# A change to a kernel

A Trainium2 kernel in raw Bass. Each change is traced through the code before it is run; then its result is given, and at the end why.

## The inputs

From the reference program:

~~~python
D_MODEL = 1024
BATCH = 1
SEQ = 1024
DEPTH = 1
CHUNK = 64
N_MEM = 256
EPS = 1e-6
GDN_HEADS = 4
GDN_DK = 128
GDN_DV = 128
CONV_K = 4
DSA_HEADS = 8
DSA_HD = 64
IDX_HEADS = 16
IDX_HD = 64
TOPK_MAX = 256
XA_HEADS = 4
XA_HD = 128
D_FF = ((8 * D_MODEL + 3 * 256 - 1) // (3 * 256)) * 256
GDN_KEY_DIM = GDN_HEADS * GDN_DK
GDN_VAL_DIM = GDN_HEADS * GDN_DV
GDN_CONV_CH = 2 * GDN_KEY_DIM + GDN_VAL_DIM
DSA_DIM = DSA_HEADS * DSA_HD
IDX_Q_DIM = IDX_HEADS * IDX_HD
IN_SPLITS = (GDN_CONV_CH, GDN_VAL_DIM, GDN_HEADS, GDN_HEADS,
             DSA_DIM, DSA_DIM, DSA_DIM, IDX_Q_DIM, IDX_HD, IDX_HEADS)
D_IN = GDN_CONV_CH + GDN_VAL_DIM + 2 * GDN_HEADS + 3 * DSA_DIM + IDX_Q_DIM + IDX_HD + IDX_HEADS
D_MIX = GDN_VAL_DIM + DSA_DIM
XA_DIM = XA_HEADS * XA_HD
kernel_name = "hybrid_gdn_dsa_memxattn_block"
_drawn_inputs = setup_inputs
def setup_inputs(seed: int = 0) -> dict:
    key = jax.random.key(seed)
    ks = jax.random.split(key, 24)
    f32 = jnp.float32
    def dense(k, fan_in, fan_out):
        return jax.random.normal(k, (DEPTH, fan_in, fan_out), f32) * fan_in ** -0.5
    def gain(k, n):
        return 1.0 + 0.02 * jax.random.normal(k, (DEPTH, n), f32)
    x = jax.random.normal(ks[0], (BATCH, SEQ, D_MODEL), f32)
    mem = jax.random.normal(ks[1], (BATCH, N_MEM, D_MODEL), f32)
    dt = jnp.exp(jax.random.uniform(ks[6], (DEPTH, GDN_HEADS), f32, np.log(1e-3), np.log(1e-1)))
    return {
        "x": x,
        "mem": mem,
        "g_mix": gain(ks[2], D_MODEL),
        "w_in": dense(ks[3], D_MODEL, D_IN),
        "conv_w": jax.random.normal(ks[4], (DEPTH, CONV_K, GDN_CONV_CH), f32) * CONV_K ** -0.5,
        "a_log": jnp.log(jax.random.uniform(ks[5], (DEPTH, GDN_HEADS), f32, 1.0, 16.0)),
        "dt_bias": dt + jnp.log(-jnp.expm1(-dt)),
        "g_gdn_out": gain(ks[7], GDN_DV),
        "g_q_dsa": gain(ks[8], DSA_HD),
        "g_k_dsa": gain(ks[9], DSA_HD),
        "w_out": dense(ks[10], D_MIX, D_MODEL),
        "g_xattn": gain(ks[11], D_MODEL),
        "g_mem": gain(ks[12], D_MODEL),
        "w_xq": dense(ks[13], D_MODEL, XA_DIM),
        "w_xkv": dense(ks[14], D_MODEL, 2 * XA_DIM),
        "g_xq": gain(ks[15], XA_HD),
        "g_xk": gain(ks[16], XA_HD),
        "w_xo": dense(ks[17], XA_DIM, D_MODEL),
        "g_ffn": gain(ks[18], D_MODEL),
        "w_gu": dense(ks[19], D_MODEL, 2 * D_FF),
        "w_down": dense(ks[20], D_FF, D_MODEL),
    }
def setup_inputs(seed=0):
    import zlib
    import numpy as np
    out = dict(_drawn_inputs(seed))
    spreads = {}
    factors = {'g_gdn_out': 6.555,
     'g_q_dsa': 8.0,
     'g_k_dsa': 8.0,
     'g_xattn': 8.0,
     'g_mem': 8.0,
     'g_xq': 8.0,
     'g_xk': 8.0,
     'g_ffn': 4.264}
    for name, (base, spread) in spreads.items():
        noise = np.random.default_rng([zlib.crc32(name.encode()), seed]).standard_normal(out[name].shape)
        drawn = base * np.exp(spread * noise) if base else spread * noise
        out[name] = __import__('jax').numpy.asarray(drawn.astype(out[name].dtype))
    for name, factor in factors.items():
        out[name] = (out[name] * factor).astype(out[name].dtype)
    return out
~~~

## The kernel

This version passes the check below. Parts that the changes do not touch are left out, as marked.

~~~python
from contextlib import ExitStack
import concourse.bass as bass
from concourse import mybir
F32 = mybir.dt.float32
F32R = mybir.dt.float32r
ALU = mybir.AluOpType
ACT = mybir.ActivationFunctionType
AX = mybir.AxisListType.X
P = 128
SEQ, D, N_MEM = 1024, 1024, 256
CHUNK = 64
KT = D // P
TT = SEQ // P
# ... lines 14 to 17 left out
SH, SD = 8, 64
# ... lines 19 to 31 left out
RING = 3
class Steps:
    def __init__(self, sem, names):
        self.sem, self.names, self.n = sem, list(names), 0
        self.at = {x: i + 1 for i, x in enumerate(self.names)}
# ... lines 37 to 43 left out
    def wait(self, eng, name, rnd=0):
# ... lines 45 to 47 left out
def build_layer(nc, x, mem, g_mix, w_in, conv_w, a_log, dt_bias, g_gdn_out, g_q_dsa, g_k_dsa, w_out,
                g_xattn, g_mem, w_xq, w_xkv, g_xq, g_xk, w_xo, g_ffn, w_gu, w_down, out):
    ctx = ExitStack()
    with ctx:
        base = (nc.sbuf_base + 63) // 64 * 64
        def at(name, shape, kb, dt=F32):
            return nc.alloc_sbuf_tensor_at(name, shape, dt, offset=base + int(kb * KB))
        def sem(name):
            return ctx.enter_context(nc.semaphore(name))
# ... lines 57 to 59 left out
        z_dram = nc.dram_tensor("z_spill", (GH, P, SEQ), F32, kind="Internal").ap()
        kv_dram = nc.dram_tensor("kv_spill", (P, 2 * 4 * N_MEM), F32, kind="Internal").ap()
        d_dram = nc.dram_tensor("dsa_spill", (12, P, SEQ), F32, kind="Internal").ap()
# ... lines 63 to 101 left out
        WR = at("WR", [P, RING, 1024], 20)
        WS = at("WS", [P, RING, 2, 1024], 32, F32R)
        HS = at("HS", [P, 2, KT, SEQ], 56, F32R)
        X = at("X", [P, TT, D], 120)
# ... lines 106 to 131 left out
        S = at("S", [P, 2, BANK], 116)
        yA = at("yA", [P, 4, SEQ], 186)
        Sl = at("Sl", [P, BANK], 202)
        vn = at("vn", [P, BANK], 204)
        zS = at("zS", [P, 4, SEQ], 152)
        qD = at("qD", [P, 4, SEQ], 100)
        kD = at("kD", [P, 4, SEQ], 136)
        sqh = at("sqh", [P, 2, BANK], 96)
        sdH = at("sdH", [P, BANK], 56)
        rsH = at("rsH", [P, BANK], 58)
        vraw = at("vraw", [P, 4, SEQ], 186)
        yB = at("yB", [P, 4, SEQ], 152)
# ... lines 144 to 149 stand in the diff
        kr = at("kr", [P, 4, N_MEM], 194)
        vr = at("vr", [P, 4, N_MEM], 198)
        gM = at("gM", [P, D], 202)
        sqk = at("sqk", [P, 4, N_MEM], 176)
        kv0 = at("kv0", [P, 2, 4 * N_MEM], 140)
        kvX = at("kvX", [P, 2, 4 * N_MEM], 192)
        qX = at("qX", [P, 4, SEQ], 168)
        sqx = at("sqx", [P, 4, SEQ], 152)
        Pb = at("Pb", [P, 2, 4 * N_MEM], 72)
        PTx = at("PTx", [P, 4, 2, BANK], 104)
# ... lines 160 to 174 left out
        N_OUT = len(units)
        units += [w_out0[k * P:(k + 1) * P, :] for k in range(8)]
        N_KV = len(units)
        units += [cols_of(w_xq0, a * P) for a in range(4)]
        N_XO = len(units)
        units += [w_xo0[k * P:(k + 1) * P, :] for k in range(4)]
        N_FF = len(units)
        PER = 6
        assert PER % RING == 0
        ups, pairs, freed = {}, {}, []
# ... lines 185 to 191 stand in the diff
        UPS_FF, PAIRS_FF = len(ups), len(pairs)
        landed = [sem(f"w_landed{i}") for i in range(RING)]
        landed_at, have = [], [0] * RING
        for n in range(N_FF):
            have[n % RING] += 32 if n == 0 else 16
            landed_at.append(have[n % RING])
        w_hi = sem("w_hi")
# ... lines 199 to 204 stand in the diff
        x_in = [sem(f"x_in{i}") for i in range(4)]
        row_in = sem("row_in")
        gB_in = sem("gB_in")
        met = sem("met")
        meetings = [0, 0, 0]
        def meet(i, eng):
            meetings[i] += 1
            eng.drain().then_inc(met, 1)
            eng.wait_ge(met, 3 * meetings[i])
        a_chain, d_chain, p_chain = sem("act_chain"), sem("dve_chain"), sem("pool_chain")
# ... lines 215 to 219 left out
        class Norm:
            def __init__(self, tag, X, n, dst, ready, nb=4):
                self.X, self.n, self.dst, self.ready, self.nb = X, n, dst, ready, nb
# ... lines 223 to 230 left out
        def norm_act(act, m, after=None):
            def evac(t):
                for j in range(2):
                    act.wait_ge(m.tr, 2 * t + j + 1)
                    act.activation(dst_of(m, 0, t, j), blocks(m.bank(t, j)), ACT.Copy).then_inc(m.hi, 1)
            for t in range(m.n):
# ... lines 237 to 239 left out
                act.activation(junk[:, t % 2, :], m.X[:, t, :], ACT.Square,
# ... lines 241 to 246 left out
                if after:
                    after(t)
            evac(m.n - 1)
        def norm_dve_lo(dve, m, t):
            for j in range(2):
                dve.wait_ge(m.hi, 2 * t + j + 1)
                dve.tensor_tensor(dst_of(m, 1, t, j), blocks(m.bank(t, j)),
                                  dst_of(m, 0, t, j).bitcast(F32), ALU.subtract).then_inc(m.lo, 1)
        def norm_dve_tile(dve, m, t, g_count):
# ... lines 256 to 262 left out
            dve.scalar_tensor_tensor(xn[:, t % 2, :], m.X[:, t, :], rs[:, t:t + 1], gB[:, :],
# ... lines 264 to 282 left out
        def up_pe(pe, n, src, width, ncol=P, between=None):
# ... lines 284 to 287 left out
            for half, (c, w) in enumerate(chunks(width)):
                acc = ps[0:ncol, 2 * (m % 2) + half, 0:w]
                for k in range(KT):
                    hi, lo = (WS[:, n % RING, s, k * ncol:(k + 1) * ncol] for s in (0, 1))
                    pe.matmul(acc, lo, src[:, 0, k, c:c + w], start=(k == 0), stop=False)
                    pe.matmul(acc, hi, src[:, 1, k, c:c + w], start=False, stop=False)
                    mm = pe.matmul(acc, hi, src[:, 0, k, c:c + w], start=False, stop=(k == KT - 1))
                    if between and half * KT + k + 1 < HALVES * KT:
                        between(half * KT + k)
            mm.then_inc(unit_done, 1)
        def up_bank(n, half):
            return ps[:, 2 * (ups[n] % 2) + half, :]
        def down_pe(pe, slots, split, blk, lhs, ready, after=None):
            for r in range(4):
                for s in range(2):
                    if r == 0:
                        pe.wait_ge(w_split, split - 1 + s)
                    if r % 2 == 0:
# ... lines 306 to 311 stand in the diff
                        xhi, xlo = lhs(s, t)
                        acc = ps[:, 4 + q, :]
                        pe.matmul(acc, xlo, whi, start=(s == 0), stop=False)
                        pe.matmul(acc, xhi, wlo, start=False, stop=False)
# ... lines 316 to 328 stand in the diff
                if after and h:
                    after(t)
        small_ev = sem("small_evac")
        wba_tr, wba_ev = sem("wba_tr"), sem("wba_ev")
        qi_hi = sem("qi_hi")
        qi_lo = sem("qi_lo")
        dots_out, relu_out, acc_out = sem("dots_out"), sem("relu_out"), sem("score_acc")
        entries = [(a, j, t, c, w) for a in range(8) for j in range(2) for t in range(TT) if (t + 1) * P > TOPK
                   for c, w in chunks((t + 1) * P)]
        PER_A = len(entries) // 8
# ... lines 339 to 344 left out
        norm1 = Norm("n1", X, TT, HS, lambda e, t: e.wait_ge(x_in[t // 2], 16), 2)
# ... lines 346 to 350 left out
        norm2 = Norm("n2", X, TT, HS, lambda e, t: e.wait_ge(down_add, 16 * 3 + 2 * t + 2), 2)
        norm3 = Norm("n3", X, TT, HS, lambda e, t: e.wait_ge(down_add, 16 * 5 + 2 * t + 2), 2)
# ... lines 353 to 362 left out
        gl = steps("gdn_pool", ["gM", "gU", "bM", "A", "Q", "X0", "T0"] + [f"X{s}" for s in LV])
# ... lines 364 to 376 left out
        lg, Lw, ex, rcp, nrm = (sem("dsa_" + x) for x in ("lg", "L", "exp", "r", "norm"))
        ptr, pta, ptd, pvd, dyb = (sem("dsa_" + x) for x in ("ptr", "pt_act", "pt_dve", "pv", "y"))
        duos = [(t, a) for q in range(TT // 2) for a in range(SH // 2) for t in (q, TT - 1 - q)]
        pt0 = [0]
        for t, a in duos:
            pt0.append(pt0[-1] + 2 * len(chunks((t + 1) * P)))
        def pt_banks(i):
            t = duos[i][0]
            per = chunks((t + 1) * P)
            return [(pt0[i] + hp * len(per) + k, hp, c, w) for hp in range(2) for k, (c, w) in enumerate(per)]
        def pt_bank(m):
            return (4, 5, 7)[m % 3]
        def pt_free(eng, m):
            if m % 2 == 0:
                eng.wait_ge(pta, m // 2 + 1)
# ... lines 392 to 398 stand in the diff
        x0p = steps("xq_pe", [f"st{u}" for u in range(4)])
        x0a = steps("xq_act", [f"sq{u}" for u in range(4)] + ["sd"])
        x0d = steps("xq_dve", ["rs"])
        x_max = sem("xa_rawmax")
        xlg, xmx, xex, xr, xpn, xptr, xpte = (sem("xa_" + x) for x in ("lg", "max", "exp", "r", "pn", "ptr", "pt"))
        xo_, xohi, xolo = sem("xa_o"), sem("xa_ohi"), sem("xa_olo")
        f_sil, f_prod, f_hi, f_lo = sem("ff_silu"), sem("ff_prod"), sem("ff_hi"), sem("ff_lo")
        f_half = sem("ff_half")
        out_sem = sem("out_stored")
        def bc(ap, shape):
# ... lines 409 to 415 left out
        def gdn_order(prep, scan_v, scan_s, dsa):
            for part in PREP:
                prep(0, part)
            for c in range(SEQ // CHUNK):
                parts = PREP[4 * (c % 4):4 * (c % 4) + 4] if c // 4 < 3 else []
                scan_v(c)
                for part in parts[:2]:
                    prep(c // 4 + 1, part)
                if 2 * (c - 12) in DSA_PARTS:
                    dsa(*DSA_PARTS[2 * (c - 12)])
                scan_s(c)
                for part in parts[2:]:
# ... lines 428 to 434 stand in the diff
            def load(n, view=None, split_at=None):
                if n >= RING:
                    sp.wait_ge(w_split, n + 1 - RING)
                slot = n % RING
                if n == 0:
                    for c, w, d in ((C_IK, 80, 0), (C_B, 8, 80)):
                        sp.dma_start(WR[:, 0, 0:KT * N_SMALL].rearrange("p (k c) -> p k c", c=N_SMALL)[:, :, d:d + w],
                                     cols_of(w_in0, c, w)).then_inc(landed[0], 16)
                elif N_OUT <= n < N_KV or n >= N_XO:
                    sp.dma_start(WR[:, slot, :], units[n]).then_inc(landed[slot], 16)
                else:
                    sp.dma_start(WR[:, slot, :].rearrange("p (k c) -> p k c", c=P), units[n]).then_inc(landed[slot], 16)
            xv = x[0].rearrange("(t p) d -> p t d", p=P)
# ... lines 448 to 454 left out
            for i in range(4):
                sp.dma_start(X[:, 2 * i:2 * i + 2, :], xv[:, 2 * i:2 * i + 2, :]).then_inc(x_in[i], 16)
# ... lines 457 to 466 left out
            for n in range(RING):
# ... lines 468 to 470 left out
            for n in range(RING, RING + 2):
# ... lines 472 to 475 left out
            for n in range(RING + 2, N_OUT + 2 * RING):
                load(n)
            sp.wait_ge(kv_out, 16)
            for s in spilled:
                sp.wait_ge(s, 16 * 8)
            sp.wait_ge(met, 3 * MEET_MIX)
            back = d_dram.rearrange("(i u) p c -> i p u c", u=4)
            sp.dma_start(vraw[:, :, :], back[2]).then_inc(qk_in[2], 16)
            gp.wait(sp, "w1", 3)
            sp.dma_start(kD[:, :, :], back[1]).then_inc(qk_in[1], 16)
            sp.dma_start(qD[:, :, :], back[0]).then_inc(qk_in[0], 16)
# ... lines 487 to 495 stand in the diff
            sp.wait_ge(norm2.xn, TT)
            sp.dma_start(gB[:, :], g_ffn[0:1, :].to_broadcast([P, D])).then_inc(gB_in, 16)
            for n in range(N_KV + 2 * RING, N_FF):
                load(n)
            with sp.Fori(0, FFG) as g:
                for j in range(PER):
                    slot = (N_FF + j) % RING
                    sp.wait_ge(w_split, g * PER + (N_FF + j + 1 - RING))
                    if j < 4:
                        c = g * 256 + (j // 2) * P + (j % 2) * D_FF
# ... lines 506 to 509 left out
            for t in range(TT):
                sp.wait_ge(down_add, 16 * (PAIRS_FF + FFG - 1) + 2 * t + 2)
                sp.dma_start(out[0, t * P:(t + 1) * P, :], X[:, t, :]).then_inc(out_sem, 16)
            sp.wait_ge(out_sem, 16 * TT)
        @block.gpsimd
        def _(pool):
# ... lines 516 to 530 left out
            step(pool.memset(Ublk[:, :], 1.0))
            pool.drain().then_inc(consts, 1)
            def split(n_split, slot, land, free, cols):
                pool.wait_ge(landed[slot], land)
                if free is not None:
                    pool.wait_ge(free[0], free[1])
                hi, lo, w = WS[:, slot, 0, 0:cols], WS[:, slot, 1, 0:cols], WR[:, slot, 0:cols]
                pool.tensor_tensor(hi, w, bc(zero1[:, 0:1], [P, cols]), ALU.add).then_inc(w_hi, 1)
                pool.wait_ge(w_hi, n_split + 1)
                pool.tensor_tensor(lo, w, hi.bitcast(F32), ALU.subtract).then_inc(w_split, 1)
            def split_of(n):
# ... lines 542 to 548 stand in the diff
            select(Ublk[:, :], [[1, P]], 0, -1)
            step(pool.memset(Ublk[0:CHUNK, CHUNK:P], 0.0))
            select(Mblk[:, :], [[-1, P]], -1, 1)
            step(pool.memset(Mblk[CHUNK:P, 0:CHUNK], 0.0))
            step(pool.memset(onesw[:, 31:32], 1.0))
            pool.memset(half_ones[0:CHUNK, 0:P], 1.0)
            pool.memset(half_ones[CHUNK:P, P:2 * P], 1.0)
            pool.memset(blkw[0:CHUNK, 30:31], 1.0)
            pool.memset(blkw[CHUNK:P, 31:32], 1.0)
            for r in (0, CHUNK):
                rows = slice(r, r + CHUNK)
                for dst, src in ((Us, Ublk), (Ms, Mblk), (I64, ident)):
                    pool.tensor_copy(dst[rows, :], src[rows, r:r + CHUNK])
# ... lines 562 to 571 left out
            for n in range(RING, N_OUT + RING):
# ... lines 573 to 577 left out
            def prep(b, part):
                B = b % 2
                if part == "in":
# ... lines 581 to 585 left out
                    for dst, by, m, name in ((gMU[:, 0, :], gdec, Ms, "gM"), (gMU[:, 1, :], gdec, Us, "gU"),
                                             (Xm[:, :], beta, Ms, "bM")):
                        if b == 0 and name == "gM":
                            pool.wait_ge(met, 3 * MEET_MIX)
                        gl.mark(pool.tensor_tensor(v8(dst), bc(by[:, 8 * b:8 * b + 8].unsqueeze(2), [P, 8, CHUNK]),
                                                   mask_of(m[:, :]), ALU.mult), name, b)
                elif part == "mask":
# ... lines 593 to 600 left out
                    gl.mark(pool.tensor_tensor(v8(Tm[:, :]), mask_of(I64[:, :]), v8(Xm[:, :]), ALU.subtract), "T0", b)
                elif part[0] == "z" or part == "decay":
# ... lines 603 to 609 left out
                    gl.mark(pool.tensor_tensor(v8(gam[:, s % 2, :]), v8(Am[:, :]),
                                               mask_of(Lev[:, s * CHUNK:(s + 1) * CHUNK]), ALU.mult), f"X{s}", b)
# ... lines 612 to 620 left out
            for i, (t, a) in enumerate(duos):
                for hp in range(2):
                    j = 2 * i + hp
                    pool.wait_ge(rcp, j + 1)
                    p = L[:, i % 3, hp, 0:(t + 1) * P]
                    pool.tensor_tensor(p, p, bc(sm8[:, 16 + j % 8:17 + j % 8], [P, (t + 1) * P]), ALU.mult).then_inc(nrm, 1)
            for n in range(N_OUT + RING, N_FF):
                split_of(n)
            land0 = [have[i] for i in range(RING)]
            with pool.Fori(0, FFG) as g:
                for j in range(PER):
                    slot = (N_FF + j) % RING
# ... lines 633 to 639 stand in the diff
                    split(g * PER + (N_FF + j), slot, g * 32 + (have[slot] + 16 * (1 + j // RING)), free, 1024)
        def tap(u, k):
            return cols_t[:, k * 12 + u:k * 12 + u + 1]
        gO, gK, gXQ, gXK, gXKQ = (cols_t[:, c:c + 1] for c in (48, 50, 54, 52, 55))
        def wcol(c0, n):
            return wba[:, :].rearrange("p (t c) -> p t c", c=24)[:, :, c0:c0 + n]
        def th(t, c0=0):
            return t[:, c0:c0 + 32].rearrange("p (t h) -> p t h", h=4)
        def rows_of(c):
            r0 = CHUNK * (c % 2)
            return c // 4, slice(r0, r0 + CHUNK), r0, 4 * ((c % 4) // 2)
        @block.tensor
        def _(pe):
# ... lines 653 to 660 left out
            for a in range(8):
# ... lines 662 to 666 left out
                for k in range(KT):
                    mm = pe.matmul(ps[:, 4 + a % 4, 0:N_MEM], KW[:, a % 2, k * P:(k + 1) * P], MT[:, k, :],
                                   start=(k == 0), stop=(k == KT - 1))
                mm.then_inc(kv_done, 1)
            pe.wait_ge(norm1.lo, 2 * TT)
            up_pe(pe, 0, HS, SEQ, N_SMALL)
# ... lines 673 to 683 left out
            up_pe(pe, 1, HS, SEQ)
# ... lines 685 to 698 left out
            up_pe(pe, 2, HS, SEQ)
# ... lines 700 to 702 left out
            for a in range(8):
# ... lines 704 to 713 left out
                steps_k = HALVES * KT - 1
# ... lines 715 to 717 left out
                up_pe(pe, a + 3, HS, SEQ, between=between)
            for u in range(2, 12):
                up_pe(pe, N_QKV + u, HS, SEQ)
# ... lines 721 to 726 left out
            for v in range(16):
                up_pe(pe, N_Z + v, HS, SEQ)
# ... lines 729 to 748 left out
            meet(0, pe)
# ... lines 750 to 755 left out
            def prep(b, part):
                B = b % 2
                if part == "in":
# ... lines 759 to 761 left out
                    for src, b0 in ((4, 0), (8, 2)):
                        for tl in range(2):
                            tok = slice((2 * b + tl) * P, (2 * b + tl + 1) * P)
                            for h in range(4):
                                mm = pe.transpose(ps[:, b0 + tl, h * P:(h + 1) * P], QKV[:, src + h, tok], ident[:, :])
                            gp.mark(mm, ("k" if src == 4 else "v") + str(tl), b)
                elif part == "gq":
                    gd.wait(pe, "kd1", b)
                    def gq(bank, src):
                        def fn(ul, par, r):
                            c0 = (2 * b + ul // 4) * P + par * CHUNK
                            c = slice(c0, c0 + CHUNK)
                            return pe.matmul(ps[r, bank, ul * CHUNK:(ul + 1) * CHUNK], QKV[:, 4 + ul % 4, c],
                                             QKV[:, src + ul % 4, c], start=True, stop=True)
# ... lines 776 to 782 left out
                elif part == "decay":
# ... lines 784 to 790 left out
                elif part == "x0":
# ... lines 792 to 795 left out
                elif part[0] in "yz":
# ... lines 797 to 801 left out
                    if part[0] == "y":
                        gl.wait(pe, f"X{s}", b)
# ... lines 804 to 812 left out
                elif part == "w":
# ... lines 814 to 861 left out
            def dsa(part, e0, e1):
                for e in range(e0, e1):
                    u, src, half = half_unit(e)
# ... lines 865 to 870 left out
                    elif part == "bc":
# ... lines 872 to 880 left out
            meet(0, pe)
# ... lines 882 to 895 left out
            meet(0, pe)
            def logits(i):
                t, a = duos[i]
# ... lines 899 to 901 left out
                for k, (c, w) in enumerate(per):
                    for hp in range(2):
# ... lines 904 to 906 left out
                        if k == len(per) - 1:
                            mm.then_inc(lg, 1)
# ... lines 909 to 917 left out
            def values(i):
                t, a = duos[i]
                for m in (pt0[i + 1] - 2, pt0[i + 1] - 1):
                    pt_free(pe, m)
                if i % 4 == 0 and i:
                    pe.wait_ge(dyb, i // 4)
# ... lines 924 to 927 left out
                        mm = pe.matmul(ps[SD * hp:SD * (hp + 1), 6, y], vtok[:, k, h * SD:(h + 1) * SD],
                                       PT[:, i % 2, hp, k * P:(k + 1) * P], start=(k == 0), stop=(k == t))
                mm.then_inc(pvd, 1)
            N = len(duos)
            logits(0)
            logits(1)
            for i in range(N):
                if i + 2 < N:
                    logits(i + 2)
                probs_tr(i)
# ... lines 938 to 944 stand in the diff
                        norm_pe_tile(pe, m, t)
                return after
            def norm_after(m):
                for t in range(5, TT):
                    norm_pe_tile(pe, m, t)
                pe.wait_ge(m.lo, 2 * TT)
# ... lines 951 to 957 stand in the diff
                x0a.wait(pe, f"sq{u}")
                for t in range(TT):
                    mm = pe.matmul(ps[:, 4, u * TT + t:u * TT + t + 1], sqx[:, u, t * P:(t + 1) * P],
                                   ones1[:, 0:1], start=True, stop=True)
                x0p.mark(mm, f"st{u}")
            for u in range(4):
                up_pe(pe, N_KV + u, HS, SEQ)
                if u:
                    xq_sums(u - 1)
            pe.wait_ge(up_freed, ups[N_XO - 1] + 1)
# ... lines 968 to 978 left out
            for t in range(TT):
# ... lines 980 to 991 left out
                if t % 4 == 3:
                    g = t // 4
                    pe.wait_ge(xpte, 2 * t + 2)
                    for h in range(4):
                        i = 4 * g + h
                        if i >= 2:
                            pe.wait_ge(xolo, i - 1)
                        for mt in range(2):
                            mm = pe.matmul(ps[:, 6 + i % 2, :], kvX[:, 1, mt * BANK + h * P:mt * BANK + (h + 1) * P], PTx[:, h, mt, :],
                                           start=(mt == 0), stop=(mt == 1))
# ... lines 1002 to 1014 stand in the diff
                    pe.wait_ge(w_split, g * PER + (N_FF + j + 1))
                    if j % 2 == 0:
                        pe.wait_ge(f_sil, g * 4 + (2 * (j // 2) + 1))
                    else:
                        pe.wait_ge(f_prod, g * 4 + (2 * (j // 2) + 1))
                    for half in range(HALVES):
                        c = slice(half * BANK, (half + 1) * BANK)
                        for k in range(KT):
                            hi, lo = (WS[:, slot, s, k * P:(k + 1) * P] for s in (0, 1))
                            pe.matmul(ps[:, b0 + half, :], lo, HS[:, 0, k, c], start=(k == 0), stop=False)
                            pe.matmul(ps[:, b0 + half, :], hi, HS[:, 1, k, c], start=False, stop=False)
                            mm = pe.matmul(ps[:, b0 + half, :], hi, HS[:, 0, k, c], start=False, stop=(k == KT - 1))
                        mm.then_inc(f_half, 1)
                down_pe(pe, [(N_FF + 4) % RING, (N_FF + 5) % RING], g * PER + (N_FF + 6), g * 16 + 16 * PAIRS_FF,
# ... lines 1029 to 1031 left out
        def _(act):
# ... lines 1033 to 1041 left out
            def mem_act(t):
                if t == 0:
                    for i in range(4):
                        act.wait_ge(nm_tr, i + 1)
                        act.activation(MT[:, 4 * (i % 2):4 * (i % 2) + 4, (i // 2) * P:(i // 2 + 1) * P], blocks(4 + i),
                                       ACT.Copy).then_inc(nm_ev, 1)
                if t >= 2:
                    kv_act(t - 2)
            def kv_act(a):
                act.wait_ge(kv_done, a + 1)
                act.activation((kr if a < 4 else vr)[:, a % 4, :], ps[:, 4 + a % 4, 0:N_MEM], ACT.Copy).then_inc(kv_ev, 1)
# ... lines 1053 to 1058 left out
            act.wait_ge(unit_done, 1)
            for half in range(HALVES):
                c = slice(half * BANK, (half + 1) * BANK)
                act.activation(wT[0:24, c], ps[64:88, half, :], ACT.Copy)
                for r in (0, SD):
                    ins = act.activation(kI[r:r + SD, 0, c], ps[0:SD, half, :], ACT.Copy)
# ... lines 1065 to 1067 left out
            for mt in range(2):
                xkp.wait(act, f"v{mt}")
                xka.mark(act.activation(kv0[:, 1, mt * BANK:(mt + 1) * BANK], ps[:, 4 + mt, :], ACT.Copy), f"v{mt}")
            def queries(a):
                act.wait_ge(unit_done, a + 2)
                if a >= 2:
                    act.wait_ge(dots_out, (a - 1) * PER_A)
                for half in range(HALVES):
                    for j in range(2):
                        r = slice(SD * j, SD * j + SD)
                        ins = act.activation(qI[r, a % 2, j, half * BANK:(half + 1) * BANK],
                                             up_bank(a + 1, half)[r, :], ACT.Copy)
# ... lines 1080 to 1083 left out
            act.activation(wcol(0, IH), w4[:, :, 0:IH], ACT.Copy, scale=IH ** -0.5 * SD ** -0.5).then_inc(wba_ev, 1)
            act.activation(wcol(IH, 8), w4[:, :, IH:24], ACT.Copy).then_inc(wba_ev, 1)
            act.wait_ge(cols_ev, 1)
            act.activation(cols_t[:, 0:53], ps[:, 5, 0:53], ACT.Copy)
            for h in range(SH):
                r = slice(SD * (h % 2), SD * (h % 2 + 1))
                act.activation(cols_t[r, 56 + h // 2:57 + h // 2], ps[r, 5, 49:50], ACT.Copy, scale=SD ** -0.5 * 2.0 ** (h + 1))
            act.activation(cols_t[:, 54:55], ps[:, 5, 51:52], ACT.Copy, scale=GD ** -0.5).then_inc(cols_sb, 1)
# ... lines 1092 to 1105 left out
            for u in range(12):
                n = N_QKV + u
                act.wait_ge(unit_done, ups[n] + 1)
                if u >= 2:
                    act.wait_ge(conv_ev, u - 1)
                act.activation(raw[:, u % 2, 3:3 + BANK], up_bank(n, 0), ACT.Copy)
                act.activation(raw[:, u % 2, 3 + BANK:3 + SEQ], up_bank(n, 1), ACT.Copy).then_inc(up_freed, 1)
# ... lines 1113 to 1125 left out
            for v in range(16):
                n = N_Z + v
                act.wait_ge(unit_done, ups[n] + 1)
                if v >= 2:
                    act.wait_ge(spilled[v % 2], 16 * (v // 2))
                for half in range(HALVES):
                    ins = act.activation(cacc[:, v % 2, half * BANK:(half + 1) * BANK], up_bank(n, half),
                                         ACT.Silu if v < 4 else ACT.Copy)
# ... lines 1134 to 1148 left out
            meet(1, act)
            def prep(b, part):
# ... lines 1151 to 1157 left out
                elif part == "decay":
# ... lines 1159 to 1162 left out
                elif part[0] == "y":
                    gp.wait(act, part, b)
                    ga.mark(act.activation(Ym[:, :], ps[:, 0, :], ACT.Copy), part, b)
                elif part == "w":
                    if b >= 2:
                        sp_.wait(act, "o", 4 * (b - 1) - 1)
                    for j in range(2):
                        gp.wait(act, f"w{j}", b)
                        ga.mark(act.activation(wTt[:, B, j * BANK:(j + 1) * BANK], ps[:, 2 + j, :], ACT.Copy),
# ... lines 1172 to 1184 left out
            def dsa(part, e0, e1):
                if part == "on":
                    o_rms(0, 0, T_ON)
                elif part == "sq":
                    for e in range(e0, e1):
                        u, src, half = half_unit(e)
# ... lines 1191 to 1194 left out
                        d0a.mark(act.activation(sqh[:, e % 2, :], src, ACT.Square), f"sq{e}")
                elif part == "sd":
# ... lines 1197 to 1199 left out
            def scan_v(c):
                r = rows_of(c)[1]
                sp_.wait(act, "v", c)
                sa_.mark(act.activation(vn[r, :], ps[r, 4, :], ACT.Copy), "vn", c)
                if c and c % 2 == 0:
                    squares(c // 2 - 1)
            def scan_s(c):
# ... lines 1207 to 1210 left out
                sa_.mark(act.activation(QKV[r, 0:4, t * P:(t + 1) * P],
                                        ps[r, 5, :].rearrange("p (h c) -> p h c", c=P), ACT.Copy), "ot", c)
# ... lines 1213 to 1215 left out
            meet(1, act)
            for t in range(TT):
                act.wait_ge(v_tr, t + 1)
                act.activation(vtok[:, t, :], ps[:, 6 + t % 2, :], ACT.Copy).then_inc(v_ev, 1)
            meet(1, act)
            def exp_of(i, hp):
                t = duos[i][0]
# ... lines 1223 to 1226 left out
                               accum_out=sm8[:, 8 + j % 8:9 + j % 8]).then_inc(ex, 1)
            def pt_act(i, hp):
                for m, own, c, w in pt_banks(i):
                    if own == hp and m % 2 == 0:
                        act.wait_ge(ptr, m + 1)
                        if i >= 2:
                            act.wait_ge(pvd, i - 1)
                        act.activation(PT[:, i % 2, hp, c:c + w], ps[:, pt_bank(m), 0:w], ACT.Copy).then_inc(pta, 1)
            def y_of(g):
                q, a = duos[4 * g]
# ... lines 1237 to 1242 stand in the diff
                    if 2 <= i < N + 2:
                        pt_act(i - 2, hp)
                    if i < N:
# ... lines 1246 to 1255 stand in the diff
                act.wait_ge(unit_done, ups[n] + 1)
                act.activation(qX[:, u, 0:BANK], up_bank(n, 0), ACT.Copy)
                act.activation(qX[:, u, BANK:SEQ], up_bank(n, 1), ACT.Copy).then_inc(up_freed, 1)
                act.wait_ge(up_freed, ups[n] + 1)
                x0a.mark(act.activation(sqx[:, u, :], qX[:, u, :], ACT.Square), f"sq{u}")
            x0p.wait(act, "st3")
            x0a.mark(act.activation(sd[:, 0:32], ps[:, 4, 0:32], ACT.Sqrt, bias=eps_t[:, 0:1], scale=1.0 / GD), "sd")
            def xprobs(t):
                act.wait_ge(xmx, t + 1)
                if t >= 2:
# ... lines 1266 to 1273 left out
            for t in range(TT):
# ... lines 1275 to 1278 left out
                for j in range(2):
                    act.wait_ge(xptr, 2 * t + j + 1)
                    act.activation(PTx[:, 2 * j:2 * j + 2, :, (t % 4) * P:(t % 4 + 1) * P],
                                   ps[:, 4 + j, :].rearrange("p (h m c) -> p h m c", h=2, c=P), ACT.Copy).then_inc(xpte, 1)
                if t % 4 == 3:
                    for h in range(4):
                        i = t - 3 + h
                        act.wait_ge(xo_, i + 1)
                        act.activation(HS[:, 0, h, (t // 4) * BANK:(t // 4 + 1) * BANK], ps[:, 6 + i % 2, :],
                                       ACT.Copy).then_inc(xohi, 1)
            norm_act(act, norm3)
            for s in (f_sil, f_hi):
                act.sem_inc(s, 1)
            with act.Fori(0, FFG) as g:
                for f in range(2):
                    act.wait_ge(f_prod, g * 4 + (2 * f + 1))
                    for half in range(HALVES):
                        c = slice(half * BANK, (half + 1) * BANK)
                        act.wait_ge(f_half, g * 8 + (4 * f + half + 2))
                        act.activation(sil[:, c], ps[:, half, :], ACT.Silu).then_inc(f_sil, 1)
                    act.wait_ge(down_out, g * 16 + 16 * PAIRS_FF)
                    for half in range(HALVES):
                        c = slice(half * BANK, (half + 1) * BANK)
                        act.wait_ge(f_prod, g * 4 + (2 * f + half + 2))
                        act.activation(AS[:, f, 0, c], prod[:, c], ACT.Copy).then_inc(f_hi, 1)
        @block.vector
        def _(dve):
# ... lines 1306 to 1316 left out
            for half in range(HALVES):
                dve.wait_ge(small_ev, half + 1)
                c = slice(half * BANK, (half + 1) * BANK)
                for r in (0, SD):
                    ins = dve.tensor_tensor(kI[r:r + SD, 1, c], ps[0:SD, half, :], kI[0:SD, 0, c].bitcast(F32),
                                            ALU.subtract)
            ins.then_inc(up_freed, 1)
            def queries_lo(a):
                for half in range(HALVES):
                    c = slice(half * BANK, (half + 1) * BANK)
                    dve.wait_ge(qi_hi, 2 * a + half + 1)
                    for j in range(2):
                        r, o = slice(SD * j, SD * j + SD), slice(SD * (1 - j), SD * (2 - j))
                        ins = dve.tensor_tensor(qI[o, a % 2, j, c], up_bank(a + 1, half)[r, :],
                                                qI[r, a % 2, j, c].bitcast(F32), ALU.subtract)
                ins.then_inc(qi_lo, 1)
                dve.wait_ge(qi_lo, a + 1)
                dve.sem_inc(up_freed, 1)
# ... lines 1335 to 1362 left out
            def top_rounds(count):
                for i in range(taken[0], min(taken[0] + count, len(PAIRS) * ROUNDS)):
# ... lines 1365 to 1392 left out
                    g0d.mark(dve.tensor_tensor(gtmp[:, 64:96], gtmp[:, 64:96], gtmp[:, 32:64], ALU.add), "sp")
# ... lines 1394 to 1418 left out
            meet(2, dve)
# ... lines 1420 to 1423 left out
            def prep(b, part):
# ... lines 1425 to 1442 left out
                elif part == "mask":
# ... lines 1444 to 1449 left out
                elif part == "decay":
# ... lines 1451 to 1457 left out
                elif part == "x0":
                    gp.wait(dve, "x0", b)
                    gd.mark(dve.tensor_tensor(v8(TTm[:, B, :]), bc(I64[:, :].unsqueeze(1), [P, 8, CHUNK]),
                                              v8(ps[:, 0, :]), ALU.subtract), "TT0", b)
                    if b:
                        top_rounds(1)
                elif part[0] == "z":
# ... lines 1465 to 1467 left out
                    gd.mark(dve.tensor_tensor(TTm[:, B, :], TTm[:, B, :], ps[:, 1, :], ALU.subtract), f"TT{s}", b)
                    if s < 5:
# ... lines 1470 to 1473 left out
                        gd.mark(dve.tensor_tensor(Tm[:, :], Tm[:, :], ps[:, 2, :], ALU.subtract), f"T{s}", b)
# ... lines 1475 to 1482 left out
                    sd_.mark(dve.tensor_tensor(new, Sl[:, :], ps[:, 6, :], ALU.add), "S", c)
                else:
                    sd_.mark(dve.tensor_copy(new, ps[:, 6, :]), "S", c)
# ... lines 1486 to 1501 left out
            def dsa(part, e0, e1):
                if part == "top":
                    top_rounds(2)
                elif part == "on":
                    top_rounds(len(PAIRS) * ROUNDS)
                    scale_o(0, 0, T_ON)
                elif part == "sq":
                    for t in range(e0 // 2, e1 // 2):
                        logit_bias(t)
                elif part == "sd":
                    d0a.wait(dve, "sd")
                    d0d.mark(dve.reciprocal(rsH[:, :], sdH[:, :]), "rs")
                elif part == "bc":
                    for e in range(e0, e1):
                        u, src, half = half_unit(e)
                        d0p.wait(dve, f"bc{e}")
                        d0d.mark(dve.scalar_tensor_tensor(src, src, gK if u < 4 else cols_t[:, 52 + u:53 + u], ps[:, e % 4, :],
                                                          ALU.mult, ALU.mult), f"n{e}")
            gdn_order(prep, scan_v, scan_s, dsa)
            meet(2, dve)
# ... lines 1522 to 1524 left out
            for t in range(TT):
                tp.wait(dve, f"tr{t}")
                td.mark(dve.scalar_tensor_tensor(yA[:, :, t * P:(t + 1) * P], blocks(t % 4), gO,
                                                 zS[:, :, t * P:(t + 1) * P], ALU.mult, ALU.mult), f"y{t}")
            meet(2, dve)
            def logits_of(i, hp):
                t, a = duos[i]
                j, n, h = 2 * i + hp, (t + 1) * P, 2 * a + hp
                dve.wait_ge(lg, j + 1)
# ... lines 1534 to 1538 left out
                                         psf[:, 2 * hp * BANK:2 * hp * BANK + n], -2.0 ** -(h + 1), -TAKEN,
                                         ALU.add, ALU.min, sm8[:, j % 8:j % 8 + 1]).then_inc(Lw, 1)
            def pt_dve(i, hp):
                for m, own, c, w in pt_banks(i):
                    if own == hp and m % 2 == 1:
                        dve.wait_ge(ptr, m + 1)
                        if i >= 2:
                            dve.wait_ge(pvd, i - 1)
                        dve.tensor_copy(PT[:, i % 2, hp, c:c + w], ps[:, pt_bank(m), 0:w]).then_inc(ptd, 1)
            def inverse(j):
                dve.wait_ge(ex, j + 1)
# ... lines 1550 to 1555 stand in the diff
                    for hp in range(2):
                        logits_of(i, hp)
                for hp in range(2):
                    if i >= 2:
# ... lines 1560 to 1566 stand in the diff
                        norm_dve_tile(dve, m, t - 2, g_count)
                return after
            def norm_after(m, g_count):
# ... lines 1570 to 1582 stand in the diff
            x0d.wait(dve, "rs")
            def xmax(t):
                dve.wait_ge(xlg, t + 1)
                if t >= 2:
                    dve.wait_ge(xex, 4 * (t - 1))
                raw_max = sm8[:, 32 + 4 * (t % 2):36 + 4 * (t % 2)]
                dve.tensor_reduce(raw_max, psf[:, 2 * (t % 2) * BANK:2 * (t % 2 + 1) * BANK].rearrange(
                    "p (h c) -> p h c", c=N_MEM), AX, ALU.max, negate=True).then_inc(x_max, 1)
                dve.wait_ge(x_max, t + 1)
                dve.tensor_tensor(sm8[:, 4 * (t % 2):4 * (t % 2) + 4], raw_max,
                                  rs[:, 0:32].rearrange("p (h t) -> p t h", t=TT)[:, t, :], ALU.mult).then_inc(xmx, 1)
            xmax(0)
            for t in range(TT):
# ... lines 1596 to 1604 left out
                if t % 4 == 3:
                    for h in range(4):
# ... lines 1607 to 1609 left out
                        dve.tensor_tensor(HS[:, 1, h, c], ps[:, 6 + i % 2, :], HS[:, 0, h, c].bitcast(F32),
                                          ALU.subtract).then_inc(xolo, 1)
            for p in range(2):
                down_dve(dve, 16 * (4 + p), after=norm_beside(norm3, 3) if p else None)
            norm_after(norm3, 3)
            for s in (f_prod, f_lo):
                dve.sem_inc(s, 1)
            with dve.Fori(0, FFG) as g:
                for f in range(2):
                    dve.wait_ge(f_hi, g * 4 + (2 * f + 1))
                    dve.wait_ge(f_lo, g * 4 + (2 * f + 1))
                    for half in range(HALVES):
                        c = slice(half * BANK, (half + 1) * BANK)
                        dve.wait_ge(f_half, g * 8 + (4 * f + half + 4))
# ... lines 1624 to 1626 left out
                        dve.tensor_tensor(AS[:, f, 1, c], prod[:, c], AS[:, f, 0, c].bitcast(F32),
                                          ALU.subtract).then_inc(f_lo, 1)
                down_dve(dve, g * 16 + 16 * PAIRS_FF)
_INS = ["x", "mem", "g_mix", "w_in", "conv_w", "a_log", "dt_bias", "g_gdn_out", "g_q_dsa", "g_k_dsa", "w_out",
        "g_xattn", "g_mem", "w_xq", "w_xkv", "g_xq", "g_xk", "w_xo", "g_ffn", "w_gu", "w_down"]
def kernel(**inputs):
# ... lines 1633 to 1637 left out
    for name in _INS:
        a = np.ascontiguousarray(inputs[name])
        arrays[f"in_{name}"] = a
        args.append(nc.dram_tensor(f"in_{name}", a.shape, mybir.dt.from_np(a.dtype), kind="ExternalInput").ap())
    out = nc.dram_tensor("out_0", (1, SEQ, D), F32, kind="ExternalOutput").ap()
# ... lines 1643 to 1645 left out
~~~

## The check

Each version is built for the chip and then run in the instruction-level simulator with its race detector on. The run must end, and the outputs must be finite and agree with the reference within bounds. A version can fail by a data race, a semaphore race, a deadlock, NaN or inf, wrong values, a read of memory that it has not written, or a refusal by the build. The simulator fills memory that was never written with NaN and refuses most reads of bytes that still belong to an earlier tile.

## Change 1, to the kernel above

~~~diff
--- before.py
+++ after.py
@@ -144,6 +144,7 @@
         vtok = at("vtok", [P, TT, BANK], 56)
         L = at("L", [P, 3, 2, SEQ], 72)
         PT = at("PT", [P, 2, 2, SEQ], 116)
+        y0lo = at("y0lo", [P, SEQ], 202, F32R)
         KW = at("KW", [P, 2, 1024], 168)
         M0 = at("M0", [P, 2, D], 176)
         MT = at("MT", [P, KT, N_MEM], 184)
@@ -185,7 +186,7 @@
         for n in range(N_FF):
             if N_OUT <= n < N_KV or n >= N_XO:
                 pairs.setdefault(n - (n - N_OUT) % 2 if n < N_KV else n - (n - N_XO) % 2, len(pairs))
-                freed.append(("pair", len(pairs)))
+                freed.append(("pair" if n not in pairs else "first", len(pairs)))
             else:
                 ups[n] = len(ups)
                 freed.append(("up", len(ups)))
@@ -199,6 +200,7 @@
         w_split = sem("w_split")
         unit_done = sem("unit_done")
         down_out = sem("down_out")
+        first_done = sem("first_of_pair_done")
         down_add = sem("down_add")
         up_freed = sem("up_freed")
         consts = sem("consts")
@@ -306,6 +308,8 @@
                         ready(s, r // 2)
                     for q in range(4):
                         t, h = (4 * r + q) // 2, q % 2
+                        if blk is None and (r, s, q) == (0, 0, 2):
+                            pe.wait_ge(dyb, len(duos) // 4)
                         if s == 0 and (r or blk is not None):
                             pe.wait_ge(down_add, (0 if blk is None else blk) + 4 * r + q - 3)
                         whi, wlo = (WS[:, slots[s], a, h * BANK:(h + 1) * BANK] for a in (0, 1))
@@ -316,13 +320,17 @@
                         mm = pe.matmul(acc, xhi, whi, start=False, stop=(s == 1))
                         if s == 1:
                             mm.then_inc(down_out, 1)
+                        elif (r, q) == (3, 3):
+                            mm.then_inc(first_done, 1)
                 if after:
                     after(r)
         def down_dve(dve, blk, first=False, after=None):
             for o in range(16):
                 t, h = o // 2, o % 2
                 dve.wait_ge(down_out, blk + o + 1)
-                if not first:
+                if first:
+                    dve.wait_ge(x_in[t // 2], 32)
+                else:
                     dve.wait_ge(down_add, blk + o - 15)
                 xs = X[:, t, h * BANK:(h + 1) * BANK]
                 dve.tensor_tensor(xs, xs, ps[:, 4 + o % 4, :], ALU.add).then_inc(down_add, 1)
@@ -392,7 +400,10 @@
             else:
                 eng.wait_ge(ptd, m // 2 + 1)
         hs_hi, hs_lo = sem("hs_hi"), sem("hs_lo")
-        xr_in = sem("x_again")
+        YS = [(10, None), (11, 12), (13, 14), (0, 1), (2, 3), (4, 5), (6, 7), (8, 9)]
+        def y_part(k, part):
+            i = YS[k][part]
+            return y0lo[:, :] if i is None else HS[:, i // KT, i % KT, :]
         xkp = steps("xk_pe", ["stat", "v0", "v1", "bc0", "bc1"])
         xka = steps("xk_act", ["sq", "sd", "v0", "v1"])
         xkd = steps("xk_dve", ["rs", "n0", "n1"])
@@ -428,7 +439,7 @@
                     prep(c // 4 + 1, part)
                 if 2 * (c - 12) + 1 in DSA_PARTS:
                     dsa(*DSA_PARTS[2 * (c - 12) + 1])
-        MEET_MIX, MEET_DSA = 1, 4
+        MEET_MIX = 1
         block = ctx.enter_context(nc.Block())
         @block.sync
         def _(sp):
@@ -487,9 +498,14 @@
             sp.dma_start(zS[:, :, :], z_dram.rearrange("u p c -> p u c")).then_inc(z_in, 16)
             ta.wait(sp, f"q{TT - 1}")
             sp.dma_start(gB[:, :], g_xattn[0:1, :].to_broadcast([P, D])).then_inc(gB_in, 16)
-            sp.wait_ge(met, 3 * MEET_DSA)
-            sp.dma_start(X[:, :, :], xv).then_inc(xr_in, 16)
+            sp.wait_ge(lg, 2 * len(duos))
+            for i in (2, 3):
+                sp.dma_start(X[:, 2 * i:2 * i + 2, :], xv[:, 2 * i:2 * i + 2, :]).then_inc(x_in[i], 16)
+            sp.wait_ge(pvd, len(duos))
+            for i in (0, 1):
+                sp.dma_start(X[:, 2 * i:2 * i + 2, :], xv[:, 2 * i:2 * i + 2, :]).then_inc(x_in[i], 16)
             sp.wait_ge(hs_lo, 4)
+            sp.wait_ge(down_out, 16)
             sp.dma_start(kvX[:, :, :].rearrange("p a c -> p (a c)"), kv_dram[:, :]).then_inc(kv_in, 16)
             for n in range(N_OUT + 2 * RING, N_KV + 2 * RING):
                 load(n)
@@ -542,7 +558,7 @@
                 free = None
                 if n >= RING:
                     kind, count = freed[n - RING]
-                    free = (unit_done, count) if kind == "up" else (down_out, 16 * count)
+                    free = {"up": (unit_done, count), "first": (first_done, count), "pair": (down_out, 16 * count)}[kind]
                 split(n, n % RING, landed_at[n], free, KT * N_SMALL if n == 0 else 1024)
             for n in range(RING):
                 split_of(n)
@@ -633,7 +649,9 @@
                     if j == 0:
                         pool.wait_ge(down_out, g * 16 + 16 * (PAIRS_FF - 1))
                         free = (f_half, g * 8 + 1)
-                    elif j < RING:
+                    elif j == 1:
+                        free = (first_done, g + PAIRS_FF)
+                    elif j == 2:
                         free = (down_out, g * 16 + 16 * PAIRS_FF)
                     else:
                         free = (f_half, g * 8 + (2 * (j - RING + 1) + 1))
@@ -938,7 +956,6 @@
                 if i:
                     values(i - 1)
             values(N - 1)
-            meet(0, pe)
             def norm_beside(m):
                 def after(r):
                     for t in ((), (0,), (1, 2), (3, 4))[r]:
@@ -951,7 +968,7 @@
             for p in range(4):
                 n = N_OUT + 2 * p
                 down_pe(pe, [n % RING, (n + 1) % RING], n + 2, 16 * p if p else None,
-                        lambda s, t: [HS[:, a, 2 * p + s, t * P:(t + 1) * P] for a in (0, 1)],
+                        lambda s, t: [y_part(2 * p + s, a)[:, t * P:(t + 1) * P] for a in (0, 1)],
                         lambda s, half: pe.wait_ge(hs_lo, 2 * p + s + 1), norm_beside(norm2) if p == 3 else None)
             norm_after(norm2)
             def xq_sums(u):
@@ -1002,13 +1019,13 @@
                         mm.then_inc(xo_, 1)
             pe.wait_ge(xpte, 2 * TT)
             pe.wait_ge(xolo, 8)
+            pe.sem_inc(f_half, 1)
             for p in range(2):
                 n = N_XO + 2 * p
                 down_pe(pe, [n % RING, (n + 1) % RING], n + 2, 16 * (4 + p),
                         lambda s, t: [HS[:, a, 2 * p + s, t * P:(t + 1) * P] for a in (0, 1)],
                         lambda s, half: None, norm_beside(norm3) if p else None)
             norm_after(norm3)
-            pe.sem_inc(f_half, 1)
             with pe.Fori(0, FFG) as g:
                 for j in range(4):
                     slot, b0 = (N_FF + j) % RING, 2 * (j % 2)
@@ -1237,6 +1254,11 @@
                 act.wait_ge(pvd, 4 * g + 4)
                 act.activation(yB[:, a:a + 2, :].rearrange("p a (t c) -> p a t c", c=P)[:, :, q:TT - q:TT - 1 - 2 * q, :],
                                ps[:, 6, :].rearrange("p (a t c) -> p a t c", a=2, c=P), ACT.Copy).then_inc(dyb, 1)
+            def y_hi(k):
+                src = yA[:, k, :] if k < 4 else yB[:, k - 4, :]
+                if k == 4:
+                    act.wait_ge(dyb, len(duos) // 4)
+                act.activation(y_part(k, 0), src, ACT.Copy).then_inc(hs_hi, 1)
             N = len(duos)
             for i in range(N + 3):
                 for hp in range(2):
@@ -1246,10 +1268,10 @@
                         exp_of(i, hp)
                 if i >= 6 and i % 4 == 2:
                     y_of(i // 4 - 1)
-            meet(1, act)
-            for k in range(KT):
-                src = yA[:, k, :] if k < 4 else yB[:, k - 4, :]
-                act.activation(HS[:, 0, k, :], src, ACT.Copy).then_inc(hs_hi, 1)
+                if i in (N // 2, N):
+                    y_hi(i // N)
+            for k in range(2, KT):
+                y_hi(k)
             norm_act(act, norm2)
             for u in range(4):
                 n = N_KV + u
@@ -1550,6 +1572,10 @@
                 if j >= 8:
                     dve.wait_ge(nrm, j - 7)
                 dve.reciprocal(sm8[:, 16 + j % 8:17 + j % 8], sm8[:, 8 + j % 8:9 + j % 8]).then_inc(rcp, 1)
+            def y_lo(k):
+                src = yA[:, k, :] if k < 4 else yB[:, k - 4, :]
+                dve.wait_ge(hs_hi, k + 1)
+                dve.tensor_tensor(y_part(k, 1), src, y_part(k, 0).bitcast(F32), ALU.subtract).then_inc(hs_lo, 1)
             N = len(duos)
             for i in range(N + 2):
                 if i < N:
@@ -1560,7 +1586,8 @@
                         pt_dve(i - 2, hp)
                     if i < N:
                         inverse(2 * i + hp)
-            meet(2, dve)
+                if i in (N // 2, N):
+                    y_lo(i // N)
             def norm_beside(m, g_count):
                 def after(t):
                     if t >= 2:
@@ -1570,13 +1597,11 @@
                 for t in (TT - 2, TT - 1):
                     norm_dve_tile(dve, m, t, g_count)
                 norm_dve_lo(dve, m, TT - 1)
-            for k in range(KT):
-                src = yA[:, k, :] if k < 4 else yB[:, k - 4, :]
-                dve.wait_ge(hs_hi, k + 1)
-                dve.tensor_tensor(HS[:, 1, k, :], src, HS[:, 0, k, :].bitcast(F32), ALU.subtract).then_inc(hs_lo, 1)
-            dve.wait_ge(xr_in, 16)
+            def y_lo_beside(t):
+                if t + 2 < KT:
+                    y_lo(t + 2)
             for p in range(4):
-                down_dve(dve, 16 * p, first=(p == 0), after=norm_beside(norm2, 2) if p == 3 else None)
+                down_dve(dve, 16 * p, first=(p == 0), after=y_lo_beside if p == 0 else norm_beside(norm2, 2) if p == 3 else None)
             norm_after(norm2, 2)
             x0a.wait(dve, "sd")
             x0d.mark(dve.reciprocal(rs[:, 0:32], sd[:, 0:32]), "rs")
~~~

### Trace

**Step 1. Hunks, in order.**
- `y0lo`, 4 KB at 202, F32R.
- `freed`: the first unit of a down pair becomes kind "first".
- New semaphore `first_done`.
- `down_pe`: wait on `dyb` before bank 6; `first_done` incremented at (r,q)=(3,3), s=0. `down_dve` first: `x_in[t // 2]` >= 32.
- `xr_in` removed; `YS`/`y_part` map each y unit's hi and lo to HS planes, except the lo of k=0, which goes to `y0lo`. `MEET_DSA` removed.
- Sync: X reloaded in four DMAs after `lg`, then `pvd`; extra `down_out` wait before kvX.
- Pool: `split_of` dictionary; FFN `j == 1` waits on `first_done`.
- PE: meet removed, lhs through `y_part`, `f_half` increment moved earlier.
- ACT: `y_hi`, called at i=16 and i=32, then k=2..7; meet removed.
- DVE: `y_lo` likewise, k=2..7 inside `down_dve` p=0; meet and `xr_in` wait removed.

**Step 2. Plane addresses.** HS plane i lies at 56+4i KB.
- k=0: hi plane 10 (96–100, old `sqh`), lo `y0lo` 202–206 (old `Sl`, `vn`, `gM`).
- k=1: planes 11, 12 (100–108). k=2: planes 13, 14 (108–116). These cover `qD`.
- k=3, 4: planes 0..3, exactly `vtok` 56–72.
- k=5, 6, 7: planes 4..9, exactly the three L slots, 72–96.

Plane 15, under PT, is unused. The sixteen destinations are distinct, so no live y part overwrites another.

**Step 3. Is plane 10 or `y0lo` written too early?** N = len(duos) = 4*4*2 = 32. `if i in (N // 2, N)` gives i=16 → k=0 and i=32 → k=1. At i=16 the users of `sqh`, `Sl` and `vn` are in `gdn_order`, closed by the meets that remain before attention. `yA[:, 0, :]` was written by DVE before its `meet(2, dve)`. `gM` is a gain of the memory stage, also earlier. Other tiles in lines 106 to 131 are unseen; none printed lies in 96–100 or 202–206 during attention.

**Step 4. k=1 over `qD[0..1]`.** Logits of every a read qD until duo 31. DVE reached i=32 after `dve.wait_ge(lg, j + 1)` with j=63, so `lg` is 64 and, since matmuls complete in order, all logits are done. That covers plane 12. For ACT's plane 11, `exp_of(31)` consumes L made by `logits_of(31)`, which increments `Lw`; its wait is in left-out lines. Independently, `pt_act(30, hp)` waits on `ptr` of duo 30, and PE issues `logits(i + 2)` at i=29 for duo 31, before `probs_tr(30)`. In-order matmul completion closes it.

**Step 5. k=2..7 over qD, vtok and L.** The ACT loop runs to i=34; 34 % 4 == 2 calls `y_of(7)`, with `act.wait_ge(pvd, 32)`. All value matmuls, and the probability transposes before them, are complete. Pool's multiplies in L precede those transposes. `y_lo(k)` waits for `hs_hi` >= k+1, posted after that point for k>=2. `y_hi(4)` reads yB, and `act.wait_ge(dyb, len(duos) // 4)` = 8 covers the same-engine write-then-read.

**Step 6. Can the cross-waits cycle?** DVE at i=16 waits `hs_hi` 1; ACT must finish `pt_act(14)` and `exp_of(16)`. DVE issued `logits_of(16)` and `pt_dve(14)` before `y_lo(0)`, and inverse(33) as well. At i=32, ACT needs `pt_act(30)`: PE's transposes of duo 30 need banks freed by DVE's `pt_dve(29)`, already issued, and Pool's nrm from inverse(61), issued at i=30. `pvd` >= 29 needs values(28), whose banks are also free. No cycle.

**Step 7. PSUM after the PE meet goes.** `down_pe` p=0 writes banks 4, 5, 6, 7. Transposes use 4, 5, 7. `values(31)` calls `pt_free` for the last two m; pt0 totals are even, so one call waits for all of `pta` and the other for all of `ptd`. Hence 4, 5 and 7 are evacuated. Bank 6 is read last by `y_of(7)`; the new `pe.wait_ge(dyb, 8)` at (0,0,2) precedes its first write, and `blk` is None only for p=0. ACT gets there without needing PE beyond `pvd` 32. Banks 0–3 are next written by norm2's transposes, which depend on xn made after `down_add`, long after the DVE logits reads.

**Step 8. X reload.** X tile t is at 120+4t. DMAs i=2,3 write 136–152, which is `kD`; `lg` >= 64 says its last reader finished. DMAs i=0,1 write 120–136, over PT's 120–132, after `pvd` >= 32. PT's writers precede those matmuls through `pta`/`ptd`. Each `x_in[i]` held 16 from the first load; the norm1 waits for 16 precede the meets. The second load brings it to 32, that is the second DMA's full 16 on top of the first's; the full count is what the Trainium skill's DMA page requires ("DMA: Bandwidth & Descriptors"). `down_dve` first waits for 32 on `x_in[t // 2]`, matching two tiles per DMA.

**Step 9. Down projection p=0..3.** p=0 needs `hs_lo` 1 and 2, both posted in DVE's loop. p=1 needs 3 and 4: `y_lo_beside(0)` and `(1)`. Last: t=5 gives k=7; t=6, 7 give nothing. `y_lo(2)` waits `hs_hi` 3 from ACT, which does not wait on DVE there. PE blocked on `down_add` in p=0 gets it from DVE adds issued before the matching y_lo.

Does norm2 overwrite y parts still needed? It writes token columns t in all planes after `down_add` >= 48+2t+2, that is, after p=3 has read column block t for s=0 and 1. `y_part(...)[:, t * P:(t + 1) * P]` keeps the same token columns, so permuting planes changes nothing.

**Step 10. kvX.** It occupies 192–200, over yA k=1..3. `hs_lo` >= 4 puts all those reads behind. The added `down_out` 16 needs only units N_OUT and N_OUT+1, loaded and split already: loads reach N_OUT+5 before this. It cannot stall.

**Step 11. Slot release.** `n not in pairs` is false only for a pair's key, its first unit. N_OUT waits `first_done` >= 1, N_OUT+1 waits `down_out` >= 16. The loop order is r, s, q, so r=3, s=0, q=3 is the last read of slot s=0; the increment sits on that matmul. In FFN g=0, with N_FF = N_XO+4: j=0 replaces N_XO+1 (`down_out` 80), j=1 replaces N_XO+2 (`first_done` 6 = PAIRS_FF), j=2 replaces N_XO+3 (`down_out` 96). At g=1, j=1 replaces the slot of j=4, and `first_done` 7 comes from iteration 0's `down_pe`. A last trip has the same form.

**Step 12. `f_half` moved.** The extra 1 satisfies only Pool's j=0 wait; readers elsewhere wait for 2 or more, from matmuls in the loop. At g=0 the early value cannot free a busy slot, because Pool also waits `down_out` 80.

**Step 13. Legality.** HS and `y0lo` are both F32R; y_lo reads hi through `bitcast(F32)`, in SBUF on all 128 partitions. One semaphore is added and one removed. Remaining meets are equal across the three engines.

**Step 14. Weighing.** The riskiest new access is PE's write to bank 6 without the meet, closed by `pe.wait_ge(dyb, len(duos) // 4)`; next is ACT's early write over qD, closed through PE order. The residual doubt is an unseen tile at 96–100 or 202–206. The forecast is a pass.

Verdict before the run: it passes the check (chance of passing: 89 in 100).

### Result

The version passed the check. It also gave the right result on a Trainium2 chip.

## Why change 1 passed

A near version failed with a data race:

~~~text
RaceCondition: Single-core race (core 0)
READ(yB_121) without proper synchronization with prior op WRITE(yB_121) which is Activation instruction #620, but this READ is only synchronized with Activation instructions through #619.
Prior Instruction I-9640 : ACT Activation wait:S[dsa_pv]>=32 out=[dt.float32@yB_121_set+2432:[[4096, 128], [1024, 2], [1, 256]]] in=[dt.float32@ps_set+3072:[[4096, 128], [1, 512]], 0, 1, 0] func=ActivationFunctionType.Copy  update:S[dsa_y]++1
Current Instruction I-9645 : ACT Activation out=[dt.float32r@HS_82_set+6144:[[16384, 128], [1, 1024]]] in=[dt.float32@yB_121_set+2048:[[4096, 128], [1, 1024]], 0, 1, 0] func=ActivationFunctionType.Copy  update:S[hs_hi]++1
~~~

From that version to this one:

~~~diff
--- before.py
+++ after.py
@@ -1257,4 +1257,6 @@
             def y_hi(k):
                 src = yA[:, k, :] if k < 4 else yB[:, k - 4, :]
+                if k == 4:
+                    act.wait_ge(dyb, len(duos) // 4)
                 act.activation(y_part(k, 0), src, ACT.Copy).then_inc(hs_hi, 1)
             N = len(duos)
~~~

The tightest place is ACT reading `yB` just after ACT itself wrote it. The change removes `meet(1, act)`, whose `eng.drain().then_inc(met, 1)` and wait used to stand between `y_of(7)` and the copies. Now `y_of(7)` runs at i=34, and `y_hi(2)` to `y_hi(7)` follow on the same queue. Inside `y_hi`, `if k == 4:` `act.wait_ge(dyb, len(duos) // 4)` waits for `dyb` 8, the increment on `y_of(7)`, before any read of `yB`. `y_lo` inherits this order through `hs_hi`.

Without that wait, the message names write I-9640 (`wait:S[dsa_pv]>=32`, `yB_121_set+2432`) and read I-9645 (`yB_121_set+2048`, output `HS_82_set+6144`). In elements, 2432 = 2048 + 3*128, so this is `y_of(7)` with q=3 and a=2, writing `yB[:, 2:4, :]`. The read is `yB[:, 2, :]` into HS plane 6, which is `y_hi(6)`.

The deciding rule comes from the message: a read on the writer's own engine still needs the write's completion. The VectorE page agrees in kind: it measured a stale ScalarE accumulator output used as the next op's `scale`. PE's separate `dyb` wait protects bank 6.

The trace in hindsight. The forecast was right. Step 5 decided it: it named `dyb` 8 as covering "the same-engine write-then-read" of `yB`. That is the near version's fault exactly, although step 14 ranked PE's write to bank 6 first. Recounting gives 32 duos, sixteen distinct HS or `y0lo` parts, `first_done` 6 and 7, and `down_out` 80 and 96. Step 3's doubt about unseen tiles at 96–100 and 202–206 is settled for this run by the pass. Step 4 leaned on left-out `Lw` lines but supplied an independent PE order. Step 7's claim about the next writers of banks 0–3 rests on left-out norm lines, and the run supports it.

To carry over. When a change removes a drain-and-meet barrier, list the reads that follow it on each engine, including those of bytes the same engine wrote just before. Each needs a wait from which the last write's completion follows, or, where the same engine wrote the bytes, an explicit drain, placed before the first such read.
